# A change to a kernel

A Trainium2 kernel in raw Bass. Each change is traced through the code before it is run; then its result is given, and at the end why.

## The inputs

From the reference program:

~~~python
D_MODEL = 1024
BATCH = 1
SEQ = 256
DEPTH = 2
N_MIXERS = 2
N_A = (DEPTH + 1) // 2
N_B = DEPTH // 2
LRU_WIDTH = D_MODEL
N_LRU_BLOCKS = 4
LRU_BLOCK = LRU_WIDTH // N_LRU_BLOCKS
CONV_WIDTH = 4
LRU_C = 8.0
A_MIN = 0.9
A_MAX = 0.999
HEAD_DIM = 64
N_HEADS = D_MODEL // HEAD_DIM
Q_BLOCK = 128
D_FF = int(math.ceil(8 * D_MODEL / 3 / 256)) * 256
RMS_EPS = 1e-6
DEPTH_2 = 1
MOBA_HEADS = 8
MOBA_HEAD_DIM = 64
MOBA_WIDTH = MOBA_HEADS * MOBA_HEAD_DIM
MOBA_BLOCK = 256
MOBA_TOPK = 3
MOBA_QCHUNK = 128
HGRN_HEADS = 4
HGRN_KDIM = 128
HGRN_VDIM = 128
HGRN_WIDTH = HGRN_HEADS * HGRN_VDIM
HGRN_CHUNK = 64
LOG_DECAY_MASK = -1e4
EXP_CLIP = 30.0
REL_BUCKETS = 32
REL_MAX_DIST = 2048
PLE_DIM = 256
NEG_INF = -1e30
IN_COLS = (MOBA_WIDTH,) * 4 + (HGRN_HEADS * HGRN_KDIM,) * 2 + (HGRN_WIDTH,) * 2 + (D_MODEL,) * 2
IN_WIDTH = sum(IN_COLS)
_drawn_inputs = setup_inputs
def setup_inputs(seed=0):
    out = dict(first_inputs(seed))
    for name, value in second_inputs(seed + 1).items():
        if name != "x":
            out[name + "_2"] = value
    return out
def setup_inputs(seed=0):
    import zlib
    import numpy as np
    out = dict(_drawn_inputs(seed))
    spreads = {}
    factors = {'lru_gate_b': 8.0,
     'q_norm_gain_2': 8.0,
     'k_norm_gain_2': 8.0,
     'hgrn_out_gain_2': 4.085,
     'rel_bias_2': 5.824}
    for name, (base, spread) in spreads.items():
        noise = np.random.default_rng([zlib.crc32(name.encode()), seed]).standard_normal(out[name].shape)
        drawn = base * np.exp(spread * noise) if base else spread * noise
        out[name] = jnp.asarray(drawn.astype(out[name].dtype))
    for name, factor in factors.items():
        out[name] = (out[name] * factor).astype(out[name].dtype)
    return out
~~~

## The kernel

This version passes the check below. Parts that the changes do not touch are left out, as marked.

~~~python
from contextlib import ExitStack
import concourse.bass as bass
from concourse import mybir
F32 = mybir.dt.float32
F32R = mybir.dt.float32r
U32 = mybir.dt.uint32
ALU = mybir.AluOpType
ACT = mybir.ActivationFunctionType
P = 128
S = 256
D = 1024
DT = D // P
# ... lines 13 to 42 left out
CHUNKS = _c
ROWS_A = (("mix_norm", 16), ("ffn_norm", 16), ("final_norm", 8), ("b_in", 16), ("conv_w", 32),
          ("conv_b", 8), ("gate_b", 16))
ROWS_B = (("lam", 8), ("norm_gain", 8), ("lb", 4), ("hgrn_gain", 4), ("q_gain", 1),
          ("k_gain", 1))
COL = {}
_r = 0
for _name, _n in ROWS_A + ROWS_B:
    COL[_name] = _r
    _r += _n
N_A = sum(n for _, n in ROWS_A)
N_B = sum(n for _, n in ROWS_B)
CONST = {}
_r = 0
for _name, _n in (("ident", 128), ("mean_d", 128), ("anti", 128), ("suffix", 128), ("neg", 128),
                  ("mean_head", 128), ("mean_v", 128), ("causal", 384), ("levels", 8 * 128),
                  ("bucket", 384)):
    CONST[_name] = _r
    _r += _n
N_CONST = _r
PIECES = [0] + [1] * (CHUNKS - 1)
for _layer in range(2):
    for _c in range(2 * FFN_PAIRS):
        PIECES[STAGES[f"ffn_in{_layer}"][0] + _c] = 2
OUT_ORDER = ((0, 0), (1, 0), (0, 1), (1, 1))
IN_ORDER = OUT_ORDER + tuple((q, r) for q in range(2, FFN_PAIRS) for r in range(2))
def unit_end(q):
    return 2 if q == 0 else 2 * q + 1
X_BANKS = (6, 7, 4, 5)
G_BANKS = (4, 5)
ACC_BANKS = ((6, 7), (4, 5))
def parts(c):
    return 4 if c == 0 else 2
def parts_done(c, n):
    return n if c == 0 else 2 * c + 2 + n
def landed(c):
    return 16 * sum(PIECES[c % RAWS:c + 1:RAWS])
MIX_ORDER = (0, 1, 2, 3, 4, 5, 10, 11, 8, 9, 12, 13, 6, 7, 14, 15, 16, 17, 18, 19, 20, 21, 22, 23)
MIX_WIDE = {4: (2, 0), 5: (2, 1), 10: (6, 0), 11: (6, 1)}
def at(i, step, base):
    return base if i is None else i * step + base
def build(nc, t, out):
    ctx = ExitStack()
    with ctx:
        def sb(name, shape, dt=F32):
            return ctx.enter_context(nc.sbuf_tensor(name, shape, dt))
        def sem(name):
            return ctx.enter_context(nc.semaphore(name))
        raw = sb("raw", [P, RAWS, CHUNK])
        whi = sb("whi", [P, RING, CHUNK], F32R)
        wlo = sb("wlo", [P, RING, CHUNK], F32R)
        const = sb("const", [P, N_CONST])
        h = sb("h", [P, 2, D])
        xhi = sb("xhi", [P, DT, S], F32R)
        xlo = sb("xlo", [P, DT, S], F32R)
        xg = sb("xg", [P, 2, PAIR])
        sq = sb("sq", [P, D])
        rs = sb("rs", [P, PAIR])
# ... lines 101 to 174 left out
        bank = [ctx.enter_context(nc.psum_tensor(f"bank{n}", [P, PAIR], F32)) for n in range(8)]
        bias_dram = nc.dram_tensor("bias_scratch", (8, 384), F32, kind="Internal").ap()
        bias_skew = nc.dram_tensor("bias_skew", (P, 8, 384), F32, kind="Internal").ap()
        def cst(name, n=128):
            return const[:, CONST[name]:CONST[name] + n]
        ident = cst("ident")
        hc8, nc8, lbv, omlb = small[:, 0:8], small[:, 8:16], small[:, 16:20], small[:, 20:24]
        sp_a, sp_b = small[:, 24:32], small[:, 32:40]
        lb_a, lb_b = small[:, 40:44], small[:, 44:48]
        eps = small[:, 48:49]
        q_gain = small[:, 49:50]
        relb = small[0:33, 84:92]
        edge = diag[:, 0, 0:24].rearrange("p (t f) -> p t f", f=DT)
        conv_bias = small[:, 92:100]
        two_gains = small[:, 92:100]
        mx, nmx, sm, rsm = (small[:, 52 + 8 * n:60 + 8 * n] for n in range(4))
        s_x = [sem(f"x_in{n}") for n in range(2)]
        s_ident, s_gain, s_par, s_const, s_p, s_relb = map(
            sem, ("ident_in", "gain_in", "par_in", "const_in", "p_in", "relb_in"))
        raw_full = [[sem(f"raw_full{n}_{half}") for half in range(2)] for n in range(RAWS)]
        hi_done, lo_dve = map(sem, ("hi_done", "lo_dve"))
        chunk_done = sem("chunk_done")
        banks_read = sem("banks_read")
        gain_t, gain_done, par_t, par_done, relb_pad, bkt_t, bkt_done, bkt_out, bias_in, p_t, p_hi, p_lo = map(
            sem, ("gain_t", "gain_done", "par_t", "par_done", "relb_pad", "bkt_t", "bkt_done", "bkt_out", "bias_in", "p_t", "p_hi",
                  "p_lo"))
        xt_mm, x_hi, x_lo, sq_ready, ms_ready, sd_ready, rt_ready, tok_ready, mean_ready, rs_ready, h2_ready = map(
            sem, ("xt_mm", "x_hi", "x_lo", "sq_ready", "ms_ready", "sd_ready", "rt_ready", "tok_ready",
                  "mean_ready", "rs_ready", "h2_ready"))
# ... lines 204 to 209 stand in the diff
        s_bucket = sem("bucket_in")
        warm_ready = sem("warm_ready")
        lru_const, gate_mm, gate_read, a_ready, mult_ready, y_ready, y_hi, y_lo = map(
            sem, ("lru_const", "gate_mm", "gate_read", "a_ready", "mult_ready", "y_ready", "y_hi", "y_lo"))
        sig_ready, gt_mm, g_hi, g_lo, acc_mm, acc_read = map(
            sem, ("sig_ready", "gt_mm", "g_hi", "g_lo", "acc_mm", "acc_read"))
        z_mm, z_read, l_ready, sp_ready, nl_hi, nl_ready, s_mm, arg_ready, w_ready, pv_mm, o_hi, o_lo = map(
            sem, ("z_mm", "z_read", "l_ready", "sp_ready", "nl_hi", "nl_ready", "s_mm", "arg_ready", "w_ready",
                  "pv_mm", "o_hi", "o_lo"))
        msq, msq_hi, msq_lo, mss, msd, mn_ready, mean_in = map(
            sem, ("msq", "msq_hi", "msq_lo", "mss", "msd", "mn_ready", "mean_in"))
        sc_mm, sc_read, nm_ready, p_exp, p_ready, pt_mm, pt_read, mpv_mm, mpv_read = map(
            sem, ("sc_mm", "sc_read", "nm_ready", "p_exp", "p_ready", "pt_mm", "pt_read",
                  "mpv_mm", "mpv_read"))
        gate_sig, ya_ready, ya_hi, ya_lo = map(sem, ("gate_sig", "ya_ready", "ya_hi", "ya_lo"))
        f_in, f_ready, k_sig, lv_sub, lv_exp, lv_ready, lv_mm, lv_read = map(
            sem, ("f_in", "f_ready", "k_sig", "lv_sub", "lv_exp", "lv_ready", "lv_mm", "lv_read"))
        yo_mm, yo_sq, yo_mean, yo_sd, yo_read, yb_ready, yb_hi, yb_lo = map(
            sem, ("yo_mm", "yo_sq", "yo_mean", "yo_sd", "yo_read", "yb_ready", "yb_hi", "yb_lo"))
        m_ready, m_hi, m_lo, pg_mm, pg_sig, fin_ready, y_out = map(
            sem, ("m_ready", "m_hi", "m_lo", "pg_mm", "pg_sig", "fin_ready", "y_out"))
        dve_own, act_own = sem("dve_own"), sem("act_own")
        w_in = t["lru_w_in"][0].rearrange("(k p) (c n) -> c p k n", p=P, n=S)
        w_gate = [t["lru_gate_w"][0][:, 2 * n:2 * n + 2].rearrange("g n (k p) d -> p g (n k) d", p=P)
                  for n in range(2)]
        w_lru_out = t["lru_w_out"][0].rearrange("(r k p) (c n) -> c r p k n", p=P, k=4, n=WIDE)
# ... lines 236 to 248 left out
        def _(sp):
            def tiles(c, n):
                return raw[:, c % RAWS, :].rearrange("p (k n) -> p k n", n=n)
            def load(c, dst, src):
                half = dst.shape[1] // 2
                for part in range(2):
# ... lines 255 to 257 left out
                    sp.dma_start(dst[:, rows], src[:, rows]).then_inc(raw_full[c % RAWS][part], 16)
            def stage(name, src, first=0, end=None):
                c0, n, _ = STAGES[name]
                for c in range(first, n if end is None else end):
                    load(c0 + c, tiles(c0 + c, src(c).shape[-1]), src(c))
# ... lines 263 to 310 left out
            for tile, name, src in rows:
                r0 = COL[name] - tile * N_A
                sp.dma_start(prow[r0:r0 + src.shape[0], tile, :], src).then_inc(s_par, 16)
# ... lines 314 to 354 left out
        def _(pe):
# ... lines 356 to 370 left out
            def columns_part(c, b, hi, lo, k0, k1, ready, count, k_tiles=DT, cols=S):
                if k0 == 0:
                    for q in range(cols // S):
                        pe.wait_ge(banks_read, b + q + 1)
                for k in range(k0, k1):
                    if k % (k_tiles // parts(c)) == 0:
                        part_ready(c, k // (k_tiles // parts(c)) + 1)
                    if k % 2 == 0:
                        pe.wait_ge(ready, count + k // 2 + 1)
                    for q in range(cols // S):
                        for m in range(2):
                            last = product(bank[(b + q) % 4][:, m * S:(m + 1) * S], c % RING,
                                           k * cols + q * S + m * P, hi[:, k, :], lo[:, k, :],
                                           k == 0 and m == 0, k == k_tiles - 1, True)
                if k1 == k_tiles:
                    last.then_inc(chunk_done, 1)
            def columns_first(c, b, hi, lo, ready, count, k_tiles=DT, cols=S):
                columns_part(c, b, hi, lo, 0, k_tiles, ready, count, k_tiles, cols)
            def columns(i, c, b, hi, lo, k_tiles=DT, cols=S, tok=False, between=None):
# ... lines 390 to 407 left out
                last.then_inc(chunk_done, 1)
# ... lines 409 to 413 left out
            def values_wide(c, b, half):
                for k in range(4):
# ... lines 416 to 418 left out
                    for a in range(2):
                        if kk == 0:
                            pe.wait_ge(banks_read, b + a + 1)
                        last = product_wide(bank[(b + a) % 4][:, :], c % RING, k, xhi[:, kk, a * P:(a + 1) * P],
                                            xlo[:, kk, a * P:(a + 1) * P], kk == 0, kk == DT - 1)
                last.then_inc(chunk_done, 1)
            def transposes(xn, j, count=None):
                for a in range(2):
                    if count is not None:
                        pe.wait_ge(banks_read, count + a + 1)
                    for m in range(2):
                        f0 = (2 * j + m) * P
                        last = nc.tensor.transpose(bank[X_BANKS[j]][:, m * S + a * P:m * S + (a + 1) * P],
# ... lines 432 to 439 left out
            def outputs_wide(name, hi, lo, ready, xn, first=None, second=None):
                c0, _, b0 = STAGES[name]
                def part(c, k0, k1):
# ... lines 443 to 456 left out
                                                hi[:, kk, a * P:(a + 1) * P], lo[:, kk, a * P:(a + 1) * P],
                                                kk == 0, kk == DT - 1)
                    if k1 == 4:
                        last.then_inc(chunk_done, 1)
                part(0, 0, 4)
                part(1, 0, 4)
                if first:
                    first()
                part(2, 0, 2)
                part(3, 0, 1)
                if second:
                    second()
                part(3, 1, 2)
                part(2, 2, 4)
                part(3, 2, 3)
                transposes(xn, 0, b0 + 4)
                part(3, 3, 4)
                transposes(xn, 1)
            def late_transposes(xn, ready, count):
                pe.wait_ge(ready, count)
                transposes(xn, 2)
                transposes(xn, 3)
            def keep_clock(n):
                for _ in range(n):
                    nc.tensor.matmul(bank[5][:, 0:P], rs[:, 0:P], rs[:, 0:P], start=True, stop=True)
            def first_transposes(j):
                for m in range(2):
                    for a in range(2):
# ... lines 485 to 490 stand in the diff
            pe.wait_ge(s_ident, 16)
            pe.wait_ge(s_gain, 16)
            nc.tensor.transpose(bank[4][:, 0:16], prow[0:16, 0, :], ident[0:16, 0:16]).then_inc(gain_t, 1)
            keep_clock(7)
            pe.wait_ge(tok_ready, 1)
            for j in range(3):
                first_transposes(j)
            def parameters():
                pe.wait_ge(s_par, 16 * 14)
                nc.tensor.transpose(bank[6][:, 0:N_A], prow[0:N_A, 0, :], ident[0:N_A, 0:N_A])
                nc.tensor.transpose(bank[6][:, N_A:N_A + N_B], prow[0:N_B, 1, :], ident[0:N_B, 0:N_B])\
                    .then_inc(par_t, 1)
            def bias_table():
                pe.wait_ge(s_bucket, 16)
                pe.wait_ge(s_relb, 16)
                pe.wait_ge(relb_pad, 1)
                nc.tensor.matmul(bank[7][0:8, 0:384], relb,
                                 const[0:33, CONST["bucket"]:CONST["bucket"] + 384],
                                 start=True, stop=True).then_inc(bkt_t, 1)
            def p_transposes():
                pe.wait_ge(s_p, 16)
                pe.wait_ge(gate_read, 6)
                for m in range(2):
                    for a in range(2):
                        last = nc.tensor.transpose(bank[5][:, m * S + a * P:m * S + (a + 1) * P],
                                                   p_tok[:, a, m * P:(m + 1) * P], ident)
                last.then_inc(p_t, 1)
            def gates(name, n0):
                c = STAGES[name][0]
                chunk_ready(None, c)
                for q in range(4):
                    n = n0 + q % 2
                    if q < 2:
                        pe.wait_ge(rc_lo, n + 1)
                    if n0:
                        pe.wait_ge(gate_read, q + 1)
                    for m in range(2):
                        for k in range(2):
                            last = product(bank[4 + q][:, m * S:(m + 1) * S], c % RING,
                                           (2 * q + k) * S + m * P, rchi[:, 2 * n + k, :],
# ... lines 531 to 537 stand in the diff
            columns_part(c0, b0, xhi, xlo, 4, DT, x_lo, 0)
            columns(None, c0 + 1, b0 + 1, xhi, xlo)
            bias_table()
            columns(None, c0 + 2, b0 + 2, xhi, xlo)
            columns(None, c0 + 3, b0 + 3, xhi, xlo)
            pe.wait_ge(par_done, 1)
            pe.wait_ge(bkt_done, 1)
            gates("gates_a", 0)
            columns(None, STAGES["branch_a"][0], STAGES["branch_a"][2], xhi, xlo)
            gates("gates_b", 2)
            c0, _, b0 = STAGES["branch_b"]
            columns(None, c0, b0, xhi, xlo)
            columns(None, c0 + 1, b0 + 1, xhi, xlo)
            p_transposes()
            columns(None, c0 + 2, b0 + 2, xhi, xlo)
            outputs_wide("lru_out", yhi, ylo, y_lo, 1)
            def gate_transposes(layer, q):
                pe.wait_ge(banks_read, STAGES[f"ffn_in{layer}"][2] + 2 * q + 1 + 5)
                if q >= 2:
                    pe.wait_ge(g_lo, FFN_PAIRS * layer + q - 1)
                for m in range(2):
                    for a in range(2):
                        last = nc.tensor.transpose(
                            bank[G_BANKS[q % 2]][:, m * S + a * P:m * S + (a + 1) * P],
                            gt[:, q % 2, a, m * P:(m + 1) * P], ident)
                last.then_inc(gt_mm, 1)
            def ffn(layer, ready, count):
                c0, _, b0 = STAGES[f"ffn_in{layer}"]
                xn = 1 + 2 * layer
                for p, (q, r) in enumerate(IN_ORDER):
# ... lines 568 to 571 left out
                    for k in range(4):
# ... lines 573 to 575 left out
                        if q == 0 and k % 2 == 0:
                            pe.wait_ge(x_lo, 4 * xn + kk // 2 + 1)
                        for a in range(2):
                            last = product_wide(bank[(b0 + 2 * q + a) % 4][:, :], (c0 + p) % RING, k,
                                                xhi[:, kk, a * P:(a + 1) * P], xlo[:, kk, a * P:(a + 1) * P],
                                                kk == 0, kk == DT - 1)
                    last.then_inc(chunk_done, 1)
# ... lines 583 to 589 left out
                for c in range(FFN_PAIRS):
# ... lines 591 to 605 left out
                    last.then_inc(chunk_done, 1)
# ... lines 607 to 653 left out
            def first_two(c0, b0, xn):
                columns_part(c0, b0, xhi, xlo, 0, 4, x_lo, 4 * xn)
                late_transposes(xn, acc_read, 2 * xn)
                columns_part(c0 + 1, b0 + 1, xhi, xlo, 0, 4, x_lo, 4 * xn)
                columns_part(c0, b0, xhi, xlo, 4, DT, x_lo, 4 * xn)
                columns_part(c0 + 1, b0 + 1, xhi, xlo, 4, DT, x_lo, 4 * xn)
            for g in range(GROUPS):
                for q in range(3):
# ... lines 662 to 664 left out
                    elif g or q != 1:
                        columns(None, c0 + 3 * g + q, b0 + 3 * g + q, xhi, xlo, tok=q == 2,
# ... lines 667 to 719 left out
            def level(j):
                pe.wait_ge(lv_ready, j + 1)
                pair = 4 + 2 * (j % 2)
# ... lines 723 to 729 left out
                for n in range(HGRN_HEADS):
                    if m == P:
                        last = nc.tensor.matmul(bank[pair][:, n * P:(n + 1) * P],
# ... lines 733 to 735 left out
                    for a in range(2):
                        u = 2 * n + a
                        dst = bank[pair + u // 4][:, u % 4 * P:(u % 4 + 1) * P]
# ... lines 739 to 758 left out
            for c in range(24):
# ... lines 760 to 764 left out
                elif c > 1:
                    columns(None, c0 + c, b0 + c, xhi, xlo)
# ... lines 767 to 797 left out
            last.then_inc(chunk_done, 1)
# ... lines 799 to 814 left out
            last.then_inc(chunk_done, 1)
            late_transposes(5, banks_read, b0 + 4 + 4)
            c0, _, b0 = STAGES["ple_gate"]
            def gate_part(c, a, k0, k1):
                n, r = divmod(c, 2)
                for k in range(k0, k1):
                    kk = 4 * r + k
                    if n == 0 and a == 0 and k % 2 == 0:
                        pe.wait_ge(x_lo, 20 + kk // 2 + 1)
                    last = product_wide(bank[(b0 + 2 * n + a) % 4][:, :], (c0 + c) % RING, k,
                                        xhi[:, kk, a * P:(a + 1) * P], xlo[:, kk, a * P:(a + 1) * P],
                                        kk == 0, kk == DT - 1)
                return last
            def gate_half(c, half):
                dst = bank[4 + half][:, 0:S]
                for k in range(4):
                    kk = 4 * (c - 2) + k
                    xh, xl = xhi[:, kk, P:], xlo[:, kk, P:]
# ... lines 833 to 837 left out
            for c in range(4):
# ... lines 839 to 851 left out
                last.then_inc(chunk_done, 1)
        @block.scalar
        def _(act):
            own = [0]
            def link(ins):
                own[0] += 1
                ins.then_inc(act_own, 1)
                act.wait_ge(act_own, own[0])
            def split_part(c, n):
                width = CHUNK // parts(c)
                part = slice(n * width, (n + 1) * width)
                if c == 0:
                    act.wait_ge(w_first[n], 16)
                else:
                    act.wait_ge(raw_full[c % RAWS][n], landed(c))
                nc.scalar.activation(whi[:, c % RING, part], raw[:, c % RAWS, part], ACT.Copy).then_inc(hi_done, 1)
            def split(c):
                if c >= RING:
                    act.wait_ge(chunk_done, c - RING + 5)
                for n in range(parts(c)):
                    split_part(c, n)
            def ahead(c):
                if c + AHEAD < CHUNKS:
                    split(c + AHEAD)
            def pair(tensor, j):
                return tensor[:, 2 * j:2 * j + 2, :].rearrange("p a n -> p (a n)")
            def x_gain(xn, j, m):
                if xn == 4:
                    return two_gains[:, 2 * j + m:2 * j + m + 1]
# ... lines 881 to 887 stand in the diff
                src = bank[j if xn == 0 else X_BANKS[j]]
                if xn == 5:
# ... lines 890 to 897 stand in the diff
                for a in range(2):
                    k = 10 * n + 2 * c + a
                    if done:
                        act.wait_ge(sq_ready, done + a - 1)
                    nc.scalar.activation(sq[:, a * WIDE:(a + 1) * WIDE], src[:, a, c * WIDE:(c + 1) * WIDE], ACT.Square,
                                         accum_out=stat[:, k:k + 1]).then_inc(sq_ready, 1)
            def norm_squares_two(c):
                norm_square(4, c, h, 16 + 4 * c)
                act.wait_ge(hg_ready, 2 * c + 2)
                norm_square(5, c, hg, 18 + 4 * c)
            def norm_root(n):
                act.wait_ge(ms_ready, n + 1)
                nc.scalar.activation(stat[:, 10 * n + 6:10 * n + 8], stat[:, 10 * n + 4:10 * n + 6], ACT.Sqrt,
                                     scale=1.0 / D, bias=eps).then_inc(sd_ready, 1)
            act.dma_start(const[:, 0:256], t["consts"][:, 0:256]).then_inc(s_ident, 16)
            act.dma_start(prow[0:16, 0, :], t["mix_norm"].rearrange("l (t p) -> (l t) p", p=P))\
                .then_inc(s_gain, 16)
            nc.scalar.preload_act_table_set("sqrt_and_others")
            act.wait_ge(s_x[0], 16)
            for c in range(2):
                act.wait_ge(s_x[c], 16)
                nc.scalar.activation(sq[:, c * WIDE:(c + 1) * WIDE], h[:, 0, c * WIDE:(c + 1) * WIDE], ACT.Square,
                                     accum_out=stat[:, 2 * c:2 * c + 1]).then_inc(sq_ready, 1)
            act.wait_ge(ms_ready, 1)
            act.wait_ge(sq_ready, 2)
            nc.scalar.activation(stat[:, 6:7], stat[:, 2:3], ACT.Sqrt, scale=1.0 / D, bias=stat[:, 4:5])
# ... lines 924 to 942 left out
            def last_tap(j):
                act.wait_ge(chunk_done, STAGES["rec"][0] + j + 5)
                for m in range(2):
                    f = 2 * j + m
                    tap = COL["conv_w"] + 3 * DT + f
                    ins = nc.scalar.activation(rc[:, j, m * S:(m + 1) * S], bank[j][:, m * S:(m + 1) * S],
                                               ACT.Identity, bias=conv_bias[:, f:f + 1],
                                               scale=par[:, tap:tap + 1])
                ins.then_inc(tap_ready, 1)
            def rec_hi(j):
                act.wait_ge(banks_read, STAGES["rec"][2] + j + 5)
                nc.scalar.activation(pair(rchi, j), rc[:, j, :], ACT.Copy).then_inc(rc_hi, 1)
            def gate_sigmoids(name, n0):
                for q in range(4):
                    if q < 3:
                        act.wait_ge(gate_mm, 3 * (n0 // 2) + q + 1)
                    else:
                        act.wait_ge(chunk_done, STAGES[name][0] + 5)
# ... lines 961 to 984 left out
            def branch_gelu(c, j):
                act.wait_ge(chunk_done, c + 5)
# ... lines 987 to 992 left out
            def y_hi_of(n):
                act.wait_ge(y_ready, n + 1)
                nc.scalar.activation(pair(yhi, n), rc[:, n, :], ACT.Copy).then_inc(y_hi, 1)
# ... lines 996 to 1002 left out
            nc.scalar.activation(bucket_bias[:, :], bank[7][0:8, 0:384], ACT.Copy).then_inc(bkt_done, 1)
# ... lines 1004 to 1025 left out
            act.wait_ge(chunk_done, 11)
# ... lines 1027 to 1039 left out
            nc.scalar.activation(phi[:, :, :].rearrange("p a n -> p (a n)"), bank[5][:, :],
                                 ACT.Copy).then_inc(p_hi, 1)
# ... lines 1042 to 1051 left out
            act.wait_ge(chunk_done, c0 + 2 + AHEAD - RING + 5)
# ... lines 1053 to 1057 left out
            def ffn(layer):
                xn = 1 + 2 * layer
                c0, _, b0 = STAGES[f"ffn_in{layer}"]
                def sigmoids(q):
                    act.wait_ge(chunk_done, c0 + unit_end(q) + 5)
# ... lines 1063 to 1069 left out
                def gate_hi(q):
                    act.wait_ge(gt_mm, FFN_PAIRS * layer + q + 1)
                    nc.scalar.activation(ghi[:, q, :], bank[G_BANKS[q % 2]][:, :], ACT.Copy).then_inc(g_hi, 1)
# ... lines 1073 to 1128 left out
            def fail_hi(g):
                for n in range(4):
                    act.wait_ge(sp_ready, 4 * g + n + 1)
                    nc.scalar.activation(nlhi[:, n, :], ee[:, n, :], ACT.Copy).then_inc(nl_hi, 1)
# ... lines 1133 to 1136 left out
            def outputs(g):
                act.wait_ge(pv_mm, g + 1)
                nc.scalar.activation(ohi[:, g, :], bank[4][:, :], ACT.Copy).then_inc(o_hi, 1)
            for g in range(GROUPS):
                for q in range(3):
# ... lines 1142 to 1148 left out
                    if q == g == 0:
                        act.wait_ge(s_const, 16)
                        nc.scalar.activation(suffix_r[:, :],
                                             const[:, CONST["suffix"]:CONST["suffix"] + 2 * P], ACT.Copy)
            nc.scalar.activation(mean_r[:, :], cst("mean_head"), ACT.Copy).then_inc(mean_in, 1)
# ... lines 1154 to 1161 left out
            src = bass.AP(bias_skew.tensor, P - 1, [[8 * 384 - 1, P], [384, 8], [1, S]])
            act.dma_start(bias[:, :, :], src).then_inc(bias_in, 16)
# ... lines 1164 to 1171 left out
            def sigmoid_to_tmp(c, src):
                act.wait_ge(banks_read, b0 + c + 5)
                nc.scalar.activation(xg[:, c % 2, :], src, ACT.Sigmoid).then_inc(gate_sig, 1)
            def head_square(kind):
                act.wait_ge(banks_read, b0 + 2 * kind + 2 + 4)
                src, dst = ((mq, e_even), (mk, qe))[kind]
                nc.scalar.activation(dst[:, :], whole(src), ACT.Square).then_inc(msq, 1)
                act.wait_ge(msq, kind + 1)
                nc.scalar.activation(square_hi[kind][:, :], dst[:, :], ACT.Copy).then_inc(msq_hi, 1)
# ... lines 1181 to 1197 left out
            def moba_copies(g):
                for n in range(4):
                    act.wait_ge(pt_mm, 4 * g + n + 1)
                    nc.scalar.activation(pt[:, n, :], bank[4 + n][:, 0:384], ACT.Copy)\
                        .then_inc(pt_read, 1)
            def decay_exp():
                act.wait_ge(f_in, 1)
                link(nc.scalar.activation(lf[:, :], whole(fb), ACT.Abs))
                nc.scalar.activation(lf[:, :], lf[:, :], ACT.Exp, scale=-1.0)
                link(nc.scalar.activation(lf_b[:, :], lf_b[:, :], ACT.Exp))
            def decay_ln():
                for n in range(HGRN_HEADS):
                    nc.scalar.activation(lf_b[:, n * S:(n + 1) * S], lf_b[:, n * S:(n + 1) * S], ACT.Ln,
                                         scale=lbv[:, n:n + 1], bias=1.0)
                nc.scalar.activation(lf[:, :], lf[:, :], ACT.Ln, bias=1.0).then_inc(f_ready, 1)
            def level(j):
                e = (e_even, e_odd)[j % 2]
                act.wait_ge(lv_sub, j)
                link(nc.scalar.activation(e[:, :], e[:, :], ACT.Abs))
                nc.scalar.activation(e[:, :], e[:, :], ACT.Exp, scale=-1.0).then_inc(lv_exp, 1)
            def split_out(n, ready, src, dst, done):
                act.wait_ge(ready, n + 1)
                nc.scalar.activation(dst, src, ACT.Copy).then_inc(done, 1)
            def gate(tensor, c, j):
                act.wait_ge(banks_read, b0 + c + 5)
                nc.scalar.activation(tensor[:, j, :], tensor[:, j, :], ACT.Sigmoid).then_inc(gate_sig, 1)
# ... lines 1224 to 1234 stand in the diff
                if c == 7:
                    moba_exp(0)
                if c == 8:
                    decay_exp()
                if c == 9:
                    decay_ln()
                if c == 10:
                    nc.scalar.activation(whole(kb), whole(fb), ACT.Sigmoid, scale=-1.0).then_inc(k_sig, 1)
                    sigmoid_to_tmp(8, qb[:, 0, :])
                    sigmoid_to_tmp(9, qb[:, 1, :])
                    nc.scalar.preload_act_table_set("natural_log_exp_and_others")
                if c == 11:
                    moba_exp(1)
                if c == 13:
                    moba_copies(1)
                if c >= 14 and c - 13 < len(LEVELS):
                    level(c - 13)
                if c == 22:
                    sigmoid_to_tmp(12, ag[:, 0, :])
                    sigmoid_to_tmp(13, ag[:, 1, :])
                    for n in range(4):
                        gate(ga, 16 + n, n)
                if c == 23:
                    for n in range(2):
                        split_out(n, ya_ready, ya[:, n, :], pair(yahi, n), ya_hi)
                    sigmoid_to_tmp(14, bg[:, 0, :])
# ... lines 1261 to 1278 left out
            for n in range(2):
                split_out(n, yb_ready, ke[:, n * PAIR:(n + 1) * PAIR], pair(ybhi, n), yb_hi)
            ahead(STAGES["up_a"][0] + 1)
            for c in range(2):
                ahead(STAGES["up_b"][0] + c)
                for n in (2 * c, 2 * c + 1):
                    split_out(n, m_ready, ga[:, n, :], pair(mhi, n), m_hi)
# ... lines 1286 to 1295 left out
            for n in range(2):
                for c in (2 * n, 2 * n + 1):
                    ahead(c0 + c)
                for a in range(2):
                    if a == 0:
                        act.wait_ge(pg_mm, n + 1)
                    elif n == 0:
                        act.wait_ge(chunk_done, c0 + 1 + 5)
                    if n:
                        act.wait_ge(fin_ready, a + 1)
                    if n and a:
                        for half in range(2):
                            cols = slice(half * S, (half + 1) * S)
                            if half:
                                act.wait_ge(chunk_done, c0 + 3 + 5)
# ... lines 1311 to 1316 left out
                        .then_inc(pg_sig, 1)
        @block.vector
        def _(dve):
            own = [0]
            def mark(ins):
                own[0] += 1
                ins.then_inc(dve_own, 1)
                return own[0]
            def link(ins):
                dve.wait_ge(dve_own, mark(ins))
            def split_part(c, n):
                width = CHUNK // parts(c)
                part = slice(n * width, (n + 1) * width)
                dve.wait_ge(hi_done, parts_done(c, n + 1))
                nc.vector.tensor_tensor(wlo[:, c % RING, part], raw[:, c % RAWS, part],
                                        whi[:, c % RING, part].bitcast(F32), ALU.subtract).then_inc(lo_dve, 1)
            def split(c):
                for n in range(parts(c)):
                    split_part(c, n)
            def ahead(c):
                if c + AHEAD < CHUNKS:
                    split(c + AHEAD)
            def pair(tensor, j):
                return tensor[:, 2 * j:2 * j + 2, :].rearrange("p a n -> p (a n)")
            def whole(tensor):
                return tensor[:, :, :].rearrange("p a n -> p (a n)")
# ... lines 1343 to 1349 stand in the diff
                                            ALU.subtract).then_inc(x_lo, 1)
                    return
# ... lines 1352 to 1360 stand in the diff
                k = 10 * n
                nc.vector.tensor_tensor(stat[:, k + 4:k + 6], stat[:, k:k + 2], stat[:, k + 2:k + 4], ALU.add)\
                    .then_inc(ms_ready, 1)
            def norm_factor(n):
                dve.wait_ge(sd_ready, n + 1)
                k = 10 * n
                nc.vector.reciprocal(stat[:, k + 8:k + 10], stat[:, k + 6:k + 8]).then_inc(rt_ready, 1)
                dve.wait_ge(rt_ready, n + 1)
            def tok(n, a):
                return stat[:, 10 * n + 8 + a:10 * n + 9 + a]
            def factor_diagonal(n):
                for a in range(2):
                    ins = nc.vector.tensor_scalar(diag[:, a, :], ident, tok(n, a), None, ALU.mult)
                ins.then_inc(tok_ready, 1)
            def factor_rows(k):
                dve.wait_ge(mean_ready, k + 1)
                nc.vector.tensor_scalar(rs[:, :].rearrange("p (o n) -> p o n", o=2),
                                        bank[7][:, 0:S].rearrange("p (o n) -> p o n", o=1)
                                        .broadcast_to([P, 2, S]), float(D), None, ALU.mult).then_inc(rs_ready, 1)
                dve.wait_ge(rs_ready, k + 1)
            def gains(name, layer=0):
                return par[:, COL[name] + layer * DT:COL[name] + (layer + 1) * DT]
            def residual(n, a, src, done):
                cols = slice(n * WIDE, (n + 1) * WIDE)
                nc.vector.tensor_tensor(h[:, a, cols], src[:, :], h[:, a, cols], ALU.add).then_inc(done, 1)
            def residual_wide(name, n):
                c0, _, b0 = STAGES[name]
                dve.wait_ge(chunk_done, c0 + 2 + n + 5)
# ... lines 1389 to 1396 left out
            def evacuate(i, c, b, dst, op=None):
                dve.wait_ge(chunk_done, c + 5)
# ... lines 1399 to 1422 left out
            for j in range(4):
# ... lines 1424 to 1426 left out
                dve.wait_ge(x_lo, j + 1)
# ... lines 1428 to 1461 left out
            def convolve(j):
                dve.wait_ge(chunk_done, STAGES["rec"][0] + j + 5)
# ... lines 1464 to 1483 left out
            def conv_lo(j):
                dve.wait_ge(rc_hi, j + 1)
                nc.vector.tensor_tensor(pair(rclo, j), rc[:, j, :], pair(rchi, j).bitcast(F32),
# ... lines 1487 to 1494 left out
            def split_alone(c, *halves):
                dve.wait_ge(chunk_done, c - RING + 5)
# ... lines 1497 to 1512 left out
            def output_lo(n):
                dve.wait_ge(y_hi, n + 1)
                nc.vector.tensor_tensor(pair(ylo, n), rc[:, n, :], pair(yhi, n).bitcast(F32),
# ... lines 1516 to 1577 left out
            def ffn(layer):
# ... lines 1579 to 1655 left out
                dve.wait_ge(chunk_done, c0o + 10 + 5)
# ... lines 1657 to 1701 left out
            for g in range(GROUPS):
                for q in range(3):
# ... lines 1704 to 1715 left out
                    if q == 0:
                        dve.wait_ge(chunk_done, c + 5)
# ... lines 1718 to 1722 left out
                    if q == 2:
                        dve.wait_ge(chunk_done, c + 5)
# ... lines 1725 to 1750 left out
            def token_values(c, dst):
                dve.wait_ge(chunk_done, c0 + c + 5)
# ... lines 1753 to 1755 left out
            def head_square_lo(kind):
                dve.wait_ge(msq_hi, kind + 1)
                nc.vector.tensor_tensor(square_lo[kind][:, :], (e_even, qe)[kind][:, :],
                                        square_hi[kind][:, :].bitcast(F32), ALU.subtract).then_inc(msq_lo, 1)
            def head_norm(kind):
                src, den, gain = ((mq, e_even, q_gain), (mk, qe, col("k_gain")))[kind]
                dve.wait_ge(msd, kind + 1)
                nc.vector.scalar_tensor_tensor(out=whole(src), in0=whole(src), scalar=gain,
# ... lines 1764 to 1837 left out
            def level_read(j):
                dve.wait_ge(lv_mm, j + 1)
                pair0 = 4 + 2 * (j % 2)
                if LEVELS[j] == P:
                    nc.vector.tensor_copy(whole(cross), bank[pair0][:, :]).then_inc(lv_read, 1)
                    return
                mask = cst("levels", 1024)[:, j * P:(j + 1) * P].bitcast(U32)
                if j == 0:
                    mask = mask.rearrange("p (o n) -> p o n", o=1).broadcast_to([P, 4, P])
                else:
                    m = LEVELS[j]
                    dve.wait_ge(lv_read, j)
                    mask = mask[:, 0:P // 2].rearrange("p (o b t) -> p o b t", o=1, t=m)\
                        .broadcast_to([P, 4, P // (2 * m), m])
                for n in range(2):
                    dst = score[:, 4 * n:4 * n + 4, :]
                    new = bank[pair0 + n][:, :].rearrange("p (u n) -> p u n", n=P)
                    if j:
                        dst = dst.rearrange("p u (b t) -> p u b t", t=2 * m)[:, :, :, m:]
                        new = new[:, :, 0:P // 2].rearrange("p u (b t) -> p u b t", t=m)
                    ins = nc.vector.copy_predicated(dst, mask, new)
                ins.then_inc(lv_read, 1)
            for c in range(24):
                if c == 8:
                    moba_scale(0)
                if c == 11:
# ... lines 1864 to 1869 stand in the diff
                    head_norm(0)
                if c == 6:
                    head_norm(1)
                if c == 7:
                    moba_max(0)
                if c == 8:
                    read(b0 + 7)
                    decay_start()
                if c == 10:
                    moba_out(0)
                    decay_sum()
                if c == 11:
                    silu(8, qb, 0, 1)
                    silu(9, qb, 1, 2)
                if c == 12:
                    decay_keys()
                if c == 14:
                    moba_out(1)
                j = c - 14
                if j >= 1:
                    level_read(j - 1)
                    if j + 2 < len(LEVELS):
                        level_start(j + 2)
                    if j + 1 < len(LEVELS):
                        level_factors(j + 1)
                if c == 1:
                    factor_rows(1)
                    evacuate(None, c0, b0, pair(mq, 0))
                if c == 5:
                    final_norm()
                if c == 0:
                    continue
                if c < 2:
                    evacuate(None, c0 + c, b, pair(mq, c))
                elif c < 4:
# ... lines 1905 to 1912 stand in the diff
                elif c < 8:
                    evacuate(None, c0 + c, b, fb[:, c - 6, :])
                elif c < 10:
                    evacuate(None, c0 + c, b, qb[:, c - 8, :])
                elif c < 12:
                    if c == 11:
                        token_values(c, vb)
                elif c < 14:
                    evacuate(None, c0 + c, b, ag[:, c - 12, :])
                elif c < 16:
                    evacuate(None, c0 + c, b, bg[:, c - 14, :])
                elif c < 20:
                    evacuate(None, c0 + c, b, ga[:, c - 16, :])
                else:
                    evacuate(None, c0 + c, b, gb[:, c - 20, :])
                if c == 14:
                    level_start(1)
                    level_start(2)
                    level_factors(1)
                if c == 22:
                    silu(12, ag, 0, 3)
                    silu(13, ag, 1, 4)
                    dve.wait_ge(mpv_read, 2)
                    for n in range(2):
                        ins = nc.vector.tensor_tensor(ya[:, n, :], ya[:, n, :], ag[:, n, :], ALU.mult)
                        ins.then_inc(ya_ready, 1)
                if c == 23:
                    for n in range(2):
                        dve.wait_ge(ya_ready, n + 1)
                        dve.wait_ge(ya_hi, n + 1)
                        nc.vector.tensor_tensor(pair(yalo, n), ya[:, n, :], pair(yahi, n).bitcast(F32),
# ... lines 1944 to 1960 left out
            for n in range(2):
# ... lines 1962 to 1964 left out
                nc.vector.tensor_tensor(pair(yblo, n), ke[:, cols], pair(ybhi, n).bitcast(F32),
                                        ALU.subtract).then_inc(yb_lo, 1)
            c0, _, b0 = STAGES["up_a"]
            for c in range(2):
                if c:
                    ahead(c0 + c)
                dve.wait_ge(chunk_done, c0 + c + 5)
# ... lines 1972 to 1976 left out
            for c in range(2):
                ahead(c0 + c)
                dve.wait_ge(chunk_done, c0 + c + 5)
# ... lines 1980 to 1986 left out
                for n in (2 * c, 2 * c + 1):
                    dve.wait_ge(m_ready, n + 1)
                    dve.wait_ge(m_hi, n + 1)
                    nc.vector.tensor_tensor(pair(mlo, n), ga[:, n, :], pair(mhi, n).bitcast(F32),
# ... lines 1991 to 2001 left out
            dve.wait_ge(chunk_done, c0 + 5)
# ... lines 2003 to 2076 left out
~~~

## The check

Each version is built for the chip and then run in the instruction-level simulator with its race detector on. The run must end, and the outputs must be finite and agree with the reference within bounds. A version can fail by a data race, a semaphore race, a deadlock, NaN or inf, wrong values, a read of memory that it has not written, or a refusal by the build. The simulator fills memory that was never written with NaN and refuses most reads of bytes that still belong to an earlier tile.

## Change 1, to the kernel above

~~~diff
--- before.py
+++ after.py
@@ -204,6 +204,7 @@
         bout_in, fgain_in, hg_ready = map(sem, ("bout_in", "fgain_in", "hg_ready"))
         sp_abs, tap_ready, rc_hi, rc_lo, sq_dve = map(
             sem, ("sp_abs", "tap_ready", "rc_hi", "rc_lo", "sq_dve"))
+        first_t, first_hi, first_lo = map(sem, ("first_t", "first_hi", "first_lo"))
         w_first = [sem(f"w_first{n}") for n in range(4)]
         bias_rows = sem("bias_rows")
         bias_added = sem("bias_added")
@@ -485,6 +486,8 @@
                         f0 = (2 * j + m) * P
                         last = nc.tensor.matmul(bank[j][:, m * S + a * P:m * S + (a + 1) * P],
                                                 h[:, a, f0:f0 + P], diag[:, a, :], start=True, stop=True)
+                    if j == 0 and m == 0:
+                        last.then_inc(first_t, 1)
                 last.then_inc(chunk_done, 1)
             pe.wait_ge(warm_ready, 1)
             keep_clock(10)
@@ -531,7 +534,9 @@
                                            rclo[:, 2 * n + k, :], k == 0, k == 1)
                     last.then_inc(gate_mm if q < 3 else chunk_done, 1)
             c0, _, b0 = STAGES["rec"]
-            columns_part(c0, b0, xhi, xlo, 0, 2, x_lo, 0)
+            columns_part(c0, b0, xhi, xlo, 0, 1, first_lo, 0)
+            pe.wait_ge(x_lo, 1)
+            columns_part(c0, b0, xhi, xlo, 1, 2, x_lo, 0)
             first_transposes(3)
             columns_part(c0, b0, xhi, xlo, 2, 4, x_lo, 0)
             parameters()
@@ -881,7 +886,9 @@
                 f = COL["mix_norm" if xn % 2 == 0 else "ffn_norm"] + xn // 2 * DT + 2 * j + m
                 return par[:, f:f + 1]
             def norm_hi(xn, j):
-                if xn == 0:
+                if xn == 0 and j == 0:
+                    act.wait_ge(first_t, 1)
+                elif xn == 0:
                     act.wait_ge(chunk_done, j + 1)
                 else:
                     act.wait_ge(xt_mm, 4 * (xn - 1) + j + 1)
@@ -890,8 +897,12 @@
                     nc.scalar.activation(pair(xhi, j), src[:, :], ACT.Copy).then_inc(x_hi, 1)
                     return
                 for m in range(2):
+                    if xn == j == 0 and m == 1:
+                        act.wait_ge(chunk_done, 1)
                     ins = nc.scalar.activation(xhi[:, 2 * j + m, :], src[:, m * S:(m + 1) * S], ACT.Identity,
                                                scale=x_gain(xn, j, m))
+                    if xn == j == 0 and m == 0:
+                        ins.then_inc(first_hi, 1)
                 ins.then_inc(x_hi, 1)
             def norm_square(n, c, src=h, done=None):
                 done = 4 * n + 2 * c if done is None else done
@@ -1224,11 +1235,12 @@
             for c in range(24):
                 if c == 9:
                     moba_copies(0)
+                if c == 4:
+                    head_square(1)
                 ahead(c0 + c)
                 if c == 2:
                     head_square(0)
                 if c == 4:
-                    head_square(1)
                     head_root(0)
                 if c == 5:
                     head_root(1)
@@ -1343,7 +1355,10 @@
             def col(name, n=0):
                 return par[:, COL[name] + n:COL[name] + n + 1]
             def norm_lo(xn, j):
-                dve.wait_ge(x_hi, 4 * xn + j + 1)
+                if xn == j == 0:
+                    dve.wait_ge(first_hi, 1)
+                else:
+                    dve.wait_ge(x_hi, 4 * xn + j + 1)
                 src = bank[j if xn == 0 else X_BANKS[j]]
                 if xn == 5:
                     nc.vector.tensor_tensor(pair(xlo, j), src[:, :], pair(xhi, j).bitcast(F32),
@@ -1352,9 +1367,13 @@
                 gain = two_gains if xn == 4 else gains("mix_norm" if xn % 2 == 0 else "ffn_norm", xn // 2)
                 for m in range(2):
                     f = 2 * j + m
+                    if xn == j == 0 and m == 1:
+                        dve.wait_ge(x_hi, 1)
                     ins = nc.vector.scalar_tensor_tensor(
                         out=xlo[:, f, :], in0=src[:, m * S:(m + 1) * S], scalar=gain[:, f:f + 1],
                         in1=xhi[:, f, :].bitcast(F32), op0=ALU.mult, op1=ALU.subtract)
+                    if xn == j == 0 and m == 0:
+                        ins.then_inc(first_lo, 1)
                 ins.then_inc(x_lo, 1)
             def norm_sum(n):
                 dve.wait_ge(sq_ready, 4 * n + 4)
@@ -1864,6 +1883,8 @@
                     moba_max(1)
                 if c == 12:
                     moba_scale(1)
+                if c == 4:
+                    head_square_lo(1)
                 ahead(c0 + c)
                 b = b0 + c
                 if c == 4:
@@ -1905,8 +1926,6 @@
                     if c == 2:
                         head_square_lo(0)
                     evacuate(None, c0 + c, b, pair(mk, c - 2))
-                    if c == 3:
-                        head_square_lo(1)
                 elif c < 6:
                     if c == 5:
                         token_values(c, mv)
~~~

### Trace

1. The hunks, in order.
- Semaphores `first_t`, `first_hi`, `first_lo` are added.
- PE `first_transposes`: the `j == 0, m == 0` matmul pair increments `first_t`. It touches `bank[0]`, columns 0 to 255.
- PE `rec`: `columns_part(..., 0, 2, x_lo, 0)` becomes tile 0 on `first_lo`, a wait on `x_lo` 1, then tile 1.
- ACT `norm_hi(0, 0)`: waits `first_t` instead of `chunk_done` 1. Half m=1 waits `chunk_done` 1, and half m=0 increments `first_hi`. It touches `bank[0]` and `xhi[:, 0:2]`.
- ACT mixer loop: `head_square(1)` moves ahead of `ahead(c0 + 4)`.
- DVE `norm_lo(0, 0)`: waits `first_hi`, then `x_hi` 1 for m=1. Half m=0 increments `first_lo`. It touches `bank[0]` and `xlo[:, 0:2]`.
- DVE mixer loop: `head_square_lo(1)` goes from the end of c=3 to the start of c=4.

2. Increments of the new semaphores. In `first_transposes(0)`, m=0 runs a=0 and a=1, so `last` is the a=1 matmul into columns 128 to 255, and `last.then_inc(first_t, 1)` attaches there. The m=1 pair reassigns `last`, so `chunk_done` sits on another instruction. In `norm_hi`, `ins` for m=0 takes `first_hi` and `ins` for m=1 takes `x_hi`; `norm_lo` has the same form. Each new semaphore is incremented once by one instruction and waited at 1. No other increment can satisfy those waits.

3. Does PE read unwritten tiles? In `columns_part(c0, b0, xhi, xlo, 0, 1, first_lo, 0)`, only k=0 runs. It waits `banks_read` at b0+1, then `part_ready(c, 1)`, then `first_lo` at 0+0+1 = 1. It reads `xhi[:, 0]` and `xlo[:, 0]`. `first_lo` follows the DVE half 0, which waited on `first_hi`, so both are written.

The second call runs k=1. Since `k % 2` is 1, there is no wait inside, but `pe.wait_ge(x_lo, 1)` stands before it. With `parts(0)` = 4 and 8 tiles, part 1 covers k=0 and k=1, so `part_ready` is not needed again. The `k == 0 and m == 0` start flag is still given once. The later calls at 2..4 are unchanged. Data order holds here.

4. Does the `rec` product overwrite `bank[0]` too early? If b0 maps to bank 0, the m=0 product would write columns that DVE still reads for m=1. The guard is `pe.wait_ge(banks_read, b + q + 1)`, unchanged and issued at k0 == 0. Its producer for the first units lies in lines left out around 1424 to 1426, near the printed `dve.wait_ge(x_lo, j + 1)`. The diff leaves that producer alone. Nothing printed shows it moving earlier.

5. Now the bank during the split, on the PE side. PE issues four matmuls into `bank[0]`: m=0/a=0 (0 to 127), m=0/a=1 (128 to 255), m=1/a=0 (256 to 383) and m=1/a=1 (384 to 511). Each names all 128 output partitions, hence all four quadrants. Previously ACT read `bank[0]` only after `chunk_done` 1, that is, after the fourth. Now `act.wait_ge(first_t, 1)` is met after the second, and ACT issues `activation(xhi[:, 0, :], src[:, 0:256], ...)`.

What keeps the third and fourth matmuls from running during that read? PE has no wait between m=0 and m=1 in the printed loop, and none in the diff. The operands `h[:, a, f0:f0 + P]` and `diag` were needed already. So PE streams 256 more columns into bank 0 while ACT reads 256 columns of bank 0.

The byte ranges are disjoint, but the Trainium skill on PSUM says that two different engines in one bank and 32-partition quadrant at once raise `PSUM_COLLISION`, even at disjoint columns. Its rule is to guard by bank and quadrant, not by address. One bank is 2 KiB, 512 fp32, and `bank[n]` is `[P, PAIR]`, where each half is S = 256 columns; both halves therefore lie in one bank. The semaphore on the matmul signals completion up to that matmul only and does not hold back the following ones. This pair is unordered.

6. The second pair on the same bank. After `first_hi`, DVE runs half 0 with `in0=src[:, 0:256]`, a read of bank 0. ACT goes on to m=1 once `chunk_done` reaches 1, reading `src[:, 256:512]`, also bank 0. ACT does not wait on `first_lo`, and DVE half 0 does not wait on `x_hi`. The two reads can overlap. The skill counts ACT-read against DVE-read on one bank as a collision too. DVE half 0 is also unordered with the two late matmuls. Previously DVE waited on `x_hi` 1, by which time ACT had left bank 0 for bank 1, so this overlap is new.

7. Could the overlap fail to occur in time? The reader needs the semaphore to arrive, and two matmuls of 128 columns are short, so the actual overlap of PE and ACT could be narrow. fp32 products and a waiting ACT make it plausible. The ACT m=1 read against the DVE m=0 read has near-equal start times, one right behind the other, so overlap is natural there. A detector that works by ordering rather than by time finds both pairs. One that compares byte ranges only finds neither; that is the open point.

8. `first_mm` on the third and fourth matmuls: `start=True` clears bits of the bank, not data, so the values in columns 0 to 255 survive. No accumulation is open in bank 0 then. Values are unaffected by this.

9. `head_square(1)` on ACT waits `banks_read` at b0+2+2+4 = b0+8, the count after unit b0+3 is evacuated. DVE evacuates it at c=3, after `ahead(c0 + 3)`, whose `hi_done` comes from ACT's c=3 `ahead`, already issued. PE's chunk at c=3 needs weights split earlier. ACT's `ahead(c0 + 4)`, now later, feeds chunk c0+4+AHEAD, which c=3 does not need. No cycle shows. It writes `qe`, as before, and `msq` reaches 2 in the same order.

10. `head_square_lo(1)` on DVE waits `msq_hi` 2. In DVE order it moves from after the c=3 evacuation to before the c=4 `ahead`, with no printed DVE instruction for c=3 or c=4 between. ACT reaches `head_square(1)` before its own c=4 `ahead`, so neither engine waits on the other's later work. PE's mean products are left out; their `msq_lo` count is unchanged.

11. Legality: no new operand kinds, only half-sized repeats of existing waits. Three more semaphores are one-off names.

12. Weighing: the counts, the data order and the mixer moves hold. The fault found is that `bank[0]` is shared by PE writes and ACT/DVE reads of opposite halves, with nothing ordering them (steps 5 and 6). The forecast is a PSUM bank conflict at the first norm. The doubt is whether the detector judges PSUM by bank or by bytes.

Verdict before the run: it fails with a data race (chance of passing: 40 in 100).

### Result

The version failed with a data race.

~~~text
PsumBankConflict: PSUM bank conflict (core 0): Activation READ(bank0) and the earlier PE WRITE(bank0) both use PSUM bank 0, partitions 0-31, and nothing orders them: the earlier instruction is PE instruction #22 and engine Activation is only synchronized with PE instructions through #20.
Prior Instruction I-810 :  PE Matmult out=[dt.float32@bank0_set+384:[[512, 128], [1, 128]]] in=[dt.float32@diag_set+128:[[256, 128], [1, 128]], dt.float32@h_set+1152:[[2048, 128], [1, 128]]] start_tensor_calc=True stop_tensor_calc=True tile_size=(128, 128) tile_position=(0, 0)  update:S[chunk_done]++1
Current Instruction I-6530 : ACT Activation wait:S[first_t]>=1 out=[dt.float32r@xhi_set:[[2048, 128], [1, 256]]] in=[dt.float32@bank0_set:[[512, 128], [1, 256]], 0, dt.float32@par_set:[[138, 128], [1, 1]], 0] func=ActivationFunctionType.Identity  update:S[first_hi]++1
~~~

## Trying a fix

Step 5 found it: PE #22 is the m=1, a=0 matmul (`bank0_set+384` is a=1) of `first_transposes(0)`, while `first_t` covers PE only through #20. A repair must give the m=0 half its own bank, which also removes step 6's ACT/DVE pair.

~~~diff
--- before.py
+++ after.py
@@ -485,5 +485,5 @@
                     for a in range(2):
                         f0 = (2 * j + m) * P
-                        last = nc.tensor.matmul(bank[j][:, m * S + a * P:m * S + (a + 1) * P],
+                        last = nc.tensor.matmul(bank[5 if j == m == 0 else j][:, m * S + a * P:m * S + (a + 1) * P],
                                                 h[:, a, f0:f0 + P], diag[:, a, :], start=True, stop=True)
                     if j == 0 and m == 0:
@@ -900,5 +900,6 @@
                     if xn == j == 0 and m == 1:
                         act.wait_ge(chunk_done, 1)
-                    ins = nc.scalar.activation(xhi[:, 2 * j + m, :], src[:, m * S:(m + 1) * S], ACT.Identity,
+                    half_src = bank[5] if xn == j == m == 0 else src
+                    ins = nc.scalar.activation(xhi[:, 2 * j + m, :], half_src[:, m * S:(m + 1) * S], ACT.Identity,
                                                scale=x_gain(xn, j, m))
                     if xn == j == 0 and m == 0:
@@ -1371,5 +1372,6 @@
                         dve.wait_ge(x_hi, 1)
                     ins = nc.vector.scalar_tensor_tensor(
-                        out=xlo[:, f, :], in0=src[:, m * S:(m + 1) * S], scalar=gain[:, f:f + 1],
+                        out=xlo[:, f, :], in0=(bank[5] if xn == j == m == 0 else src)[:, m * S:(m + 1) * S],
+                        scalar=gain[:, f:f + 1],
                         in1=xhi[:, f, :].bitcast(F32), op0=ALU.mult, op1=ALU.subtract)
                     if xn == j == 0 and m == 0:
~~~

Half 0 now lives in `bank[5]`, where only `keep_clock` on PE writes before it, and half 1 in `bank[0]`. Each bank goes PE, ACT, DVE in order. PE waits on `x_lo` 1 before `gates` reuses bank 5. The `rec` product at k=0 still writes bank 0 and relies on `banks_read`, whose first producer is left out but likely follows the `x_lo` wait. That, or a hidden use of bank 5, is the risk. Chance of passing: 80 in 100.

The patched version passed the check.

The run confirms that the `bank[5]` split passes; the patched version was not run on a chip. It cures the fault and keeps every early hand-off, at the price of `bank[5]` until `x_lo` reaches 1, since conflicts count by bank. The paragraph that opens the try misplaces PE #22: `bank0_set+384` with `update:S[chunk_done]++1` is m=1, a=1, and a=0 is #21. Its "must" is too strict: a wait of ACT for `chunk_done` 1 before its first read would also order the reported pair, but would give up the early start and leave step 6's ACT and DVE reads unordered. The forecast guessed at left-out lines for the `banks_read` producer and hidden users of bank 5. No hunk was tested alone.

## Why change 1 failed

The deciding rule, in the Trainium skill's page on PSUM and in the message, is that two engines must be ordered per bank and 32-partition quadrant, not per address. In the earlier kernel `chunk_done` at 1 came after all four matmuls, and DVE waited for `x_hi` 1. After the change ACT reads `bank[0]` at `first_t` 1, which covers neither m=1 matmul. On a chip such an overlap can raise error 1004 and give the reader mostly wrong data, with no arbitration. Whether these two instructions overlap in time there is not run.

The trace in hindsight. Step 5 decided it, and it holds. The message settles the doubt of steps 7 and 12: the detector judges by bank and ordering, not by bytes. Step 6's second pair, ACT's m=1 read against DVE's m=0 read, is not named by the message. The patched version lacks it, since those reads use `bank[0]` and `bank[5]`. Step 4 has one false clause: the m=0 product writes columns 0 to 255, while DVE's m=1 half reads columns 256 to 511, so the two would share the bank and not the columns; the m=1 product of the same call writes the columns that DVE reads. Step 4 also rested on left-out lines, and steps 9 and 10 partly did too; the patched version passed with those parts of the change unaltered.

To carry over. When a wait on a whole PSUM bank's completion is replaced by a wait on its first half, check whether another engine still writes or reads the other half of that bank and quadrant; disjoint columns do not separate them.
